# Reordering the chunks of the heads without a value group, with the softmax, transposes and mix of every head kept inside that head

A Trainium2 kernel in raw Bass, reviewed for correctness before it was run.

## The reference

~~~python
import math
import jax, jax.numpy as jnp
from jax import lax
import numpy as np
D_MODEL = 2048
BATCH = 1
SEQ = 256
DEPTH = 1
HEAD_DIM = 128
N_HEAD_SLOTS = 8
DILATED_GROUPS = ((128, 1), (512, 4), (2048, 16))
N_GROUPS = len(DILATED_GROUPS)
ATTN_WIDTH = N_HEAD_SLOTS * HEAD_DIM
POOL_WINDOWS = (2, 4, 8, 16)
N_POOL_GROUPS = len(POOL_WINDOWS)
POOL_WIDTH = D_MODEL // 2
POOL_GROUP = POOL_WIDTH // N_POOL_GROUPS
N_BRANCHES = 2
SPLIT_SIZES = (N_GROUPS * ATTN_WIDTH,
               N_GROUPS * ATTN_WIDTH,
               N_GROUPS * ATTN_WIDTH,
               ATTN_WIDTH,
               POOL_WIDTH,
               POOL_WIDTH,
               N_BRANCHES * D_MODEL)
IN_WIDTH = sum(SPLIT_SIZES)
DEEPNORM_ALPHA = (2.0 * DEPTH) ** 0.25
DEEPNORM_BETA = (8.0 * DEPTH) ** -0.25
LN_EPS = 1e-5
NEG_INF = -1e30
kernel_name = "hybrid_dilated_attn_pool_gated_deepnorm"
def layer_norm(x, gamma, beta):
    xf = x.astype(jnp.float32)
    mu = jnp.mean(xf, axis=-1, keepdims=True)
    var = jnp.mean(jnp.square(xf - mu), axis=-1, keepdims=True)
    y = (xf - mu) * lax.rsqrt(var + LN_EPS) * gamma.astype(jnp.float32) + beta.astype(jnp.float32)
    return y.astype(x.dtype)
def dilated_window_attention(q, k, v, window, dilation):
    B, S, H, hd = q.shape
    steps = window // dilation
    span = steps * dilation
    Sp = -(-S // span) * span
    L = Sp // dilation
    nb = L // steps
    def to_blocks(t):
        t = jnp.pad(t, ((0, 0), (0, Sp - S), (0, 0), (0, 0)))
        t = t.reshape(B, L, dilation, H, hd).transpose(0, 2, 1, 3, 4)
        return t.reshape(B, dilation, nb, steps, H, hd)
    def with_prev(t):
        prev = jnp.pad(t[:, :, :-1], ((0, 0), (0, 0), (1, 0), (0, 0), (0, 0), (0, 0)))
        return jnp.concatenate([prev, t], axis=3)
    qb = to_blocks(q)
    kb = with_prev(to_blocks(k))
    vb = with_prev(to_blocks(v))
    scores = jnp.einsum('brnqhd,brnkhd->brnhqk', qb, kb,
                        preferred_element_type=jnp.float32) * (hd ** -0.5)
    qi = np.arange(steps)[:, None]
    kj = np.arange(2 * steps)[None, :]
    dist = steps + qi - kj
    blk = np.arange(nb)[:, None, None]
    mask = (dist >= 0) & (dist <= steps) & ((blk > 0) | (kj >= steps))[...]
    scores = jnp.where(jnp.asarray(mask)[None, None, :, None], scores, NEG_INF)
    m = jnp.max(scores, axis=-1, keepdims=True)
    e = jnp.exp(scores - m)
    den = jnp.sum(e, axis=-1)
    o = jnp.einsum('brnhqk,brnkhd->brnqhd', e.astype(v.dtype), vb,
                   preferred_element_type=jnp.float32)
    o = o / jnp.transpose(den, (0, 1, 2, 4, 3))[..., None]
    lse = m[..., 0] + jnp.log(den)
    o = o.reshape(B, dilation, L, H, hd).transpose(0, 2, 1, 3, 4).reshape(B, Sp, H, hd)[:, :S]
    lse = jnp.transpose(lse, (0, 1, 2, 4, 3)).reshape(B, dilation, L, H)
    lse = lse.transpose(0, 2, 1, 3).reshape(B, Sp, H)[:, :S]
    return o, lse
def causal_pool_mixer(u, w_pool, pool_scale):
    B, S, _ = u.shape
    uf = u.astype(jnp.float32)
    c = jnp.concatenate([jnp.zeros((B, 1, POOL_WIDTH), jnp.float32), jnp.cumsum(uf, axis=1)], axis=1)
    hi = np.arange(1, S + 1)
    outs = []
    for g, w in enumerate(POOL_WINDOWS):
        lo = np.maximum(hi - w, 0)
        cnt = np.minimum(hi, w).astype(np.float32)
        sl = slice(g * POOL_GROUP, (g + 1) * POOL_GROUP)
        window_sum = jnp.take(c[..., sl], hi, axis=1) - jnp.take(c[..., sl], lo, axis=1)
        outs.append(window_sum / jnp.asarray(cnt)[None, :, None] - uf[..., sl])
    p = jnp.stack(outs, axis=2).astype(u.dtype)
    y = jnp.einsum('bsgc,gcd->bsgd', p, w_pool).reshape(B, S, POOL_WIDTH)
    return y * pool_scale
def hybrid_layer(x, w_in, b_gate, w_pool, pool_scale, w_proj_attn, w_proj_pool, w_out, ln_gamma, ln_beta):
    B, S, _ = x.shape
    h = jnp.einsum('bsd,de->bse', x, w_in)
    idx = list(np.cumsum(SPLIT_SIZES)[:-1])
    q, k, v, z_attn, u_pool, z_pool, g_pre = jnp.split(h, idx, axis=-1)
    q = q.reshape(B, S, N_GROUPS, N_HEAD_SLOTS, HEAD_DIM)
    k = k.reshape(B, S, N_GROUPS, N_HEAD_SLOTS, HEAD_DIM)
    v = v.reshape(B, S, N_GROUPS, N_HEAD_SLOTS, HEAD_DIM)
    outs, lses = [], []
    for g, (window, dilation) in enumerate(DILATED_GROUPS):
        o_g, lse_g = dilated_window_attention(q[:, :, g], k[:, :, g], v[:, :, g], window, dilation)
        outs.append(o_g)
        lses.append(lse_g)
    wts = jax.nn.softmax(jnp.stack(lses, axis=0), axis=0)
    o = jnp.sum(wts[..., None] * jnp.stack(outs, axis=0), axis=0).reshape(B, S, ATTN_WIDTH)
    y_attn = o.astype(x.dtype) * jax.nn.silu(z_attn)
    y_pool = causal_pool_mixer(u_pool, w_pool, pool_scale) * jax.nn.silu(z_pool)
    gates = jax.nn.sigmoid((g_pre + b_gate).astype(jnp.float32)).astype(x.dtype)
    g_attn, g_pool = jnp.split(gates, 2, axis=-1)
    merged = g_attn * jnp.einsum('bsc,cd->bsd', y_attn, w_proj_attn) \
        + g_pool * jnp.einsum('bsc,cd->bsd', y_pool, w_proj_pool)
    out = jnp.einsum('bsd,de->bse', merged, w_out)
    return layer_norm(DEEPNORM_ALPHA * x + out, ln_gamma, ln_beta)
def setup_inputs(seed: int = 0) -> dict:
    key = jax.random.key(seed)
    ks = jax.random.split(key, 11)
    f32 = jnp.float32
    x = jax.random.normal(ks[0], (BATCH, SEQ, D_MODEL), f32)
    w_in = jax.random.normal(ks[1], (DEPTH, D_MODEL, IN_WIDTH), f32) * D_MODEL ** -0.5
    b_gate = jax.random.normal(ks[2], (DEPTH, N_BRANCHES * D_MODEL), f32) * 0.02
    w_pool = jax.random.normal(ks[3], (DEPTH, N_POOL_GROUPS, POOL_GROUP, POOL_GROUP), f32) * POOL_GROUP ** -0.5
    pool_scale = 1.0 + 0.02 * jax.random.normal(ks[4], (DEPTH, POOL_WIDTH), f32)
    w_proj_attn = jax.random.normal(ks[5], (DEPTH, ATTN_WIDTH, D_MODEL), f32) * ATTN_WIDTH ** -0.5 * DEEPNORM_BETA
    w_proj_pool = jax.random.normal(ks[6], (DEPTH, POOL_WIDTH, D_MODEL), f32) * POOL_WIDTH ** -0.5 * DEEPNORM_BETA
    w_out = jax.random.normal(ks[7], (DEPTH, D_MODEL, D_MODEL), f32) * D_MODEL ** -0.5 * DEEPNORM_BETA
    ln_gamma = 1.0 + 0.02 * jax.random.normal(ks[8], (DEPTH, D_MODEL), f32)
    ln_beta = 0.02 * jax.random.normal(ks[9], (DEPTH, D_MODEL), f32)
    return {"x": x, "w_in": w_in, "b_gate": b_gate, "w_pool": w_pool, "pool_scale": pool_scale,
            "w_proj_attn": w_proj_attn, "w_proj_pool": w_proj_pool, "w_out": w_out,
            "ln_gamma": ln_gamma, "ln_beta": ln_beta}
def reference(x, w_in, b_gate, w_pool, pool_scale, w_proj_attn, w_proj_pool, w_out, ln_gamma, ln_beta):
    for layer in range(DEPTH):
        x = hybrid_layer(x, w_in[layer], b_gate[layer], w_pool[layer], pool_scale[layer],
                         w_proj_attn[layer], w_proj_pool[layer], w_out[layer],
                         ln_gamma[layer], ln_beta[layer])
    return x
_drawn_inputs = setup_inputs
def setup_inputs(seed=0):
    import zlib
    import numpy as np
    out = dict(_drawn_inputs(seed))
    spreads = {}
    factors = {'b_gate': 8.0,
     'pool_scale': 8.0,
     'w_proj_attn': 3.109,
     'ln_gamma': 2.862,
     'ln_beta': 2.783}
    for name, (base, spread) in spreads.items():
        noise = np.random.default_rng([zlib.crc32(name.encode()), seed]).standard_normal(out[name].shape)
        drawn = base * np.exp(spread * noise) if base else spread * noise
        out[name] = __import__('jax').numpy.asarray(drawn.astype(out[name].dtype))
    for name, factor in factors.items():
        out[name] = (out[name] * factor).astype(out[name].dtype)
    return out
~~~

## The kernel before

This version passed the check below.

Parts that the change does not touch are left out, as marked.

~~~python
from contextlib import ExitStack
import numpy as np
import concourse.bass as bass
from concourse import mybir
F32 = mybir.dt.float32
F32R = mybir.dt.float32r
ALU = mybir.AluOpType
ACT = mybir.ActivationFunctionType
P = 128
SEQ = 256
D_MODEL = 2048
HEADS = 8
HEAD_DIM = 128
DILATED = ((128, 1), (512, 4), (2048, 16))
GROUPS = len(DILATED)
POOL_WINDOWS = (2, 4, 8, 16)
POOL_GROUP = 256
POOL_WIDTH = D_MODEL // 2
POOL_TILES = POOL_WIDTH // P
POOL_STEPS = 4
POOL_COEFS = POOL_STEPS + 1
LN_EPS = 1e-5
ALPHA = 2.0 ** 0.25
SCALE = HEAD_DIM ** -0.5
NEG_INF = -1e30
TT = SEQ // P
KT = D_MODEL // P
OT = D_MODEL // P
HALF = KT // 2
CHUNK = KT * P
RING = 3
AHEAD = 2
WARM_UP = 8
KEEP_UP = 10
PIECES = tuple((k, k + 2) for k in range(0, KT, 2))
ABREAST = RING
SIDE_BY_SIDE = 5
BY_CHUNK = 3
APART = (ABREAST - 1, ABREAST)
PIECE_COLS = SEQ + ABREAST * P
A_STEPS = HEADS
B_STEPS, B_CHUNKS = 4, 12
QK, V_GROUP, V_CHUNKS, V_TILES = 2 * GROUPS, 4, 4, 6
A_BANKED = QK + 3
def groups_by(h):
    return -(-GROUPS * (h + 1) // V_GROUP)
def has_values(h):
    return groups_by(h) > groups_by(h - 1)
def a_chunks(h):
    return A_BANKED + V_CHUNKS * has_values(h)
def z_attn_at(h):
    return a_chunks(h) - 3
START = [sum(a_chunks(h) for h in range(before)) for before in range(A_STEPS + 1)]
POOL_MAP = START[A_STEPS]
BANKED = [A_BANKED * h + (j if j < QK else max(j - (a_chunks(h) - A_BANKED), QK))
          for h in range(A_STEPS) for j in range(a_chunks(h))]
MAP_ORDER = (2, 3, 0, 1)
def value_runs(group):
    first = group * V_GROUP % V_TILES
    fits = min(V_GROUP, V_TILES - first)
    runs = [(0, first, fits)] + ([(fits, 0, V_GROUP - fits)] if fits < V_GROUP else [])
    return [tuple(P * tile for tile in run) for run in runs]
B_FIRST = POOL_MAP + 1
C_FIRST = B_FIRST + B_STEPS * B_CHUNKS
CHUNKS = C_FIRST + OT
BLOCK = 512
ROWS = 5
BLOCKS = D_MODEL // BLOCK
BLOCK_CHUNKS = OT // BLOCKS
BLOCK_KT = KT // BLOCK_CHUNKS
FROM = 1
SCORES_AFTER, SOFTMAX_SUM, PT_AFTER, PT_SPLIT = 6, 7, 8, 9
VALUE_PARTS = [TT * sum(len(value_runs(g)) for g in range(before)) for before in range(groups_by(A_STEPS - 1) + 1)]
KEYS = SEQ + (GROUPS - 1) * P
PT_BANKS = 2
PAD = 16
LINE = 512
FIRST_TOGETHER, A_TOGETHER, B_TOGETHER = 2, 1, 1
assert all(dilation % TT == 0 for _, dilation in DILATED[1:])
TOKENS = np.arange(SEQ).reshape(P, TT).T.reshape(-1)
def banked(n, j):
    c = n + j
    return BANKED[c] if c < POOL_MAP else A_STEPS * A_BANKED + c - B_FIRST
def bank_of(n, j):
    c = n + j
    return BANKED[c] % 2 if c < POOL_MAP else c % 2
def banked_per(n):
    return B_CHUNKS
def layer_kernel(nc, first_d, x_d, stream_d, bias_d, scale_d, gamma_d, rows_d, row_kind_d, ident_d, mask_d,
                 coef_d, inv_d, beta_d, out_d):
    with ExitStack() as ctx:
        def sem(name):
            return ctx.enter_context(nc.semaphore(name))
        def psum(name, shape):
            return ctx.enter_context(nc.psum_tensor(name, shape, F32))
        arena = ctx.enter_context(nc.sbuf_tensor("arena", [P, 206 * 256], F32))
# ... lines 97 to 164 left out
        HALF_BLOCK = BLOCK // 2
# ... lines 166 to 218 left out
        N_CONSTS = 6
        CONSTS = 16 * N_CONSTS
# ... lines 221 to 242 left out
        def apart(j):
            return attn_ps[:, (j - APART[0]) * 512:(j - APART[0] + 1) * 512]
        def landed(eng, n, j, i, per):
            eng.wait_ge(raw_landed[(n + j) % RING], 16 * ((n + j) // RING) + i * (16 * per // RING))
        @block.sync
        def _(sp):
            def load(slot, chunk):
                sp.dma_start(w_raw[:, slot, :], stream_d[chunk, :, :]).then_inc(raw_landed[slot], 16)
            for q, (before, upto) in enumerate(PIECES):
                lies = slice(P * before * PIECE_COLS, P * upto * PIECE_COLS)
# ... lines 253 to 274 left out
        def _(pe):
            mm, turn = nc.tensor.matmul, nc.tensor.transpose
            def product(out, a_hi, a_lo, b_hi, b_lo, first=True, last=True):
                mm(out, a_hi, b_hi, start=first, stop=False)
                mm(out, a_hi, b_lo, start=False, stop=False)
                return mm(out, a_lo, b_hi, start=False, stop=last)
            def k_tiles(slot, ks, moving):
                for k in ks:
                    bank, tile, first, last = moving(k)
                    mm(bank, w_hi[:, slot, k * P:(k + 1) * P], tile.rearrange("p a s -> p (a s)"),
                       start=first, stop=False)
                for k in ks:
                    bank, tile, first, last = moving(k)
                    done = mm(bank[:, SEQ:2 * SEQ], w_lo[:, slot, k * P:(k + 1) * P], tile[:, 0, :],
                              start=False, stop=last)
                return done
            def chunk(n, j, i, per, moving, together=A_TOGETHER):
                slot = (n + j) % RING
                for half in range(2):
                    pe.wait_ge(lo_split, 2 * (n + j) + half + 1 + i * (2 * per))
                    for k in range(half * HALF, (half + 1) * HALF, together):
                        done = k_tiles(slot, range(k, k + together), moving)
                done.then_inc(chunk_done, 1)
            def next_bank(n, j, i):
                pe.wait_ge(proj_free, FROM + banked(n, j) + i * banked_per(n))
            def from_x(bank):
                return lambda k: (proj_ps[:, bank, :], xt[:, k, :, :], k == 0, k == KT - 1)
            def first_bank(n):
                return apart(n) if n in APART else proj_ps[:, n, :]
            def first_part(n, q):
                bank, ks = first_bank(n), range(*PIECES[q])
                pe.wait_ge(piece_hi_done, parts_done(n, q))
                for k in ks:
                    pe.wait_ge(x_lo_done, x_parts_done(k))
                    mm(bank, w_hi[:, n, k * P:(k + 1) * P], xt[:, k, :, :].rearrange("p a s -> p (a s)"),
                       start=(k == 0), stop=False)
                pe.wait_ge(piece_lo_done, parts_done(n, q))
                for k in ks:
                    done = mm(bank[:, SEQ:2 * SEQ], w_lo[:, n, k * P:(k + 1) * P], xt[:, k, 0, :],
                              start=False, stop=(k == KT - 1))
                return done
            def first_chunks():
# ... lines 317 to 319 left out
                for n in range(ABREAST):
                    for q in range(SIDE_BY_SIDE, len(PIECES)):
                        done = first_part(n, q)
                    done.then_inc(chunk_done, 1)
            def scores(i):
                pe.wait_ge(qk_split, i * (2 * GROUPS) + 2 * GROUPS)
                pe.wait_ge(pt_split, FROM + i * PT_BANKS)
                for t in range(TT):
                    q = slice(t * P, (t + 1) * P)
# ... lines 329 to 351 left out
            def values(c, i):
                group, n = groups_by(i) - 1, START[i] + QK + c
                if c == 0:
                    pe.wait_ge(v_split, FROM + VALUE_PARTS[group])
                for kk in range(BLOCK_KT):
                    k, cols = c * BLOCK_KT + kk, slice(kk * BLOCK, (kk + 1) * BLOCK)
                    if kk % 2 == 0:
                        pe.wait_ge(lo_split, 2 * n + kk // 2 + 1)
                    for t in range(TT):
                        tokens = slice(t * P, (t + 1) * P)
                        done = product(v_ps[t][:, :], xt[:, k, 0, tokens], xt[:, k, 1, tokens],
                                       w_hi[:, n % RING, cols], w_lo[:, n % RING, cols], k == 0, k == KT - 1)
                done.then_inc(chunk_done, 1)
            def mix(i):
                pe.wait_ge(pt_split, FROM + i * PT_BANKS + PT_BANKS)
                pe.wait_ge(v_split, FROM + VALUE_PARTS[groups_by(i)])
                pe.wait_ge(mixed_free, FROM + i)
                out = mixed_ps[:, :].rearrange("p (a q) -> p a q", a=2)
                tiles = [(0, 0)] + [(g, kt) for g in range(1, GROUPS) for kt in range(TT)] + [(0, 1)]
                for g, kt in tiles:
                    tile = (i * GROUPS + g) % V_TILES
                    v = slice(tile * P, (tile + 1) * P)
                    if g == 0:
                        queries, bank, cols = slice(0, SEQ), 0, slice(kt * SEQ, (kt + 1) * SEQ)
                    else:
                        queries, bank = slice(kt * P, (kt + 1) * P), 1
                        cols = slice((g - 1) * SEQ + kt * P, (g - 1) * SEQ + (kt + 1) * P)
                    mm(out[:, :, queries], v_hi[:, kt, v], pt[:, bank, :, cols],
                       start=(g, kt) == tiles[0], stop=False)
                    done = mm(out[:, 1, queries], v_lo[:, kt, v], pt[:, bank, 0, cols],
                              start=False, stop=(g, kt) == tiles[-1])
                done.then_inc(mixed_ready, 1)
            pe.wait_ge(zeros_ready, 1)
            for _ in range(WARM_UP):
                mm(mixed_ps[:, :], zeros[:, 0:P], zeros[:, :], start=True, stop=True)
            pe.sem_inc(chunk_done, FROM)
            def pool_map():
                pe.wait_ge(lo_split, 2 * POOL_MAP + 2)
                pe.wait_ge(pool_split, POOL_TILES)
                pe.wait_ge(v_split, FROM + VALUE_PARTS[-1])
                slot = POOL_MAP % RING
                for g in MAP_ORDER:
                    if g == 0:
                        pe.wait_ge(pt_split, FROM + A_STEPS * PT_BANKS)
                    for m in range(2):
                        for kk in range(2):
                            cols = slice((g * 2 + kk) * POOL_GROUP + m * P, (g * 2 + kk) * POOL_GROUP + (m + 1) * P)
                            last = product(attn_ps[:, g * 512 + m * SEQ:g * 512 + (m + 1) * SEQ],
                                           w_hi[:, slot, cols], w_lo[:, slot, cols],
                                           p_hi[:, 2 * g + kk, :], p_lo[:, 2 * g + kk, :],
                                           first=(kk == 0), last=(kk == 1))
                    last.then_inc(pool_ready if g != MAP_ORDER[-1] else chunk_done, 1)
            def head(i, first):
                for j in range(a_chunks(i)):
                    n = START[i] + j
                    if first and j < ABREAST:
                        if j == 0:
                            first_chunks()
                    elif QK <= j < z_attn_at(i):
                        values(j - QK, i)
                    elif first and j in APART:
                        chunk(n, 0, 0, 0, lambda k: (apart(ABREAST), xt[:, k, :, :], k == 0, k == KT - 1),
                              FIRST_TOGETHER)
                    else:
                        chunk(n, 0, 0, 0, from_x(bank_of(n, 0)), FIRST_TOGETHER if first and j < QK else A_TOGETHER)
                    if not (first and j < ABREAST):
                        next_bank(n, 0, 0)
                    if j == SCORES_AFTER:
                        scores(i)
                    if j == PT_AFTER:
                        turn_probs(i)
                    if j == 0 and i > 0 and not has_values(i - 1):
                        mix(i - 1)
            for i in range(A_STEPS):
                head(i, i == 0)
                if has_values(i):
                    mix(i)
            pool_map()
            mix(A_STEPS - 1)
            next_bank(B_FIRST, 0, 0)
            def from_y(k):
                bank, kk = k // HALF, k % HALF
                return (attn_ps[:, bank * 512:(bank + 1) * 512], (ya, yp)[bank][:, kk, :, :],
                        kk == 0, kk == HALF - 1)
            with pe.Fori(0, B_STEPS) as i:
                for j in range(B_CHUNKS):
                    bank = (B_FIRST + j) % 2
                    if j % 3 < 2:
                        chunk(B_FIRST, j, i, B_CHUNKS, from_x(bank), B_TOGETHER)
                    else:
                        pe.wait_ge(y_split, HEADS)
                        pe.wait_ge(yp_split, POOL_TILES // 2)
                        chunk(B_FIRST, j, i, B_CHUNKS, from_y, B_TOGETHER)
                    if j % 3 != 1:
                        next_bank(B_FIRST, j, i)
            def out_weights(n, part):
                return (last_hi, last_lo)[part][:, :] if n == CHUNKS - 1 else (w_hi, w_lo)[part][:, n % RING, :]
            def out_products(n, kk, t):
                c, k = (n - C_FIRST) // BLOCK_CHUNKS, (n - C_FIRST) % BLOCK_CHUNKS * BLOCK_KT + kk
# ... lines 451 to 456 left out
            for n in range(C_FIRST, CHUNKS - BLOCK_CHUNKS):
                if n == C_FIRST + BLOCK_CHUNKS - 1:
                    pe.wait_ge(merged_split, OT)
                for kk in range(BLOCK_KT):
                    if kk % 2 == 0:
                        pe.wait_ge(lo_split, 2 * n + kk // 2 + 1)
                    for t in range(TT):
                        done = out_products(n, kk, t)
                done.then_inc(chunk_done, 1)
            for n in range(CHUNKS - BLOCK_CHUNKS, CHUNKS):
                for kk in range(BLOCK_KT):
# ... lines 468 to 489 left out
        def _(act):
            activation = nc.scalar.activation
            def hi_part(slot, half):
                cols = slice(half * HALF * P, (half + 1) * HALF * P)
                activation(w_hi[:, slot, cols], w_raw[:, slot, cols], ACT.Copy).then_inc(hi_split, 1)
            def split_hi(n, j, i, per):
                landed(act, n, j, i, per)
                if n or j >= RING or per:
                    act.wait_ge(chunk_done, FROM + n + j - AHEAD + i * per)
                for half in range(2):
                    hi_part((n + j) % RING, half)
            def correction(n, j, i, per, pair=False, own_bank=False):
                act.wait_ge(chunk_done, FROM + n + j + 1 + i * per)
                if pair:
                    act.wait_ge(proj_free, FROM + banked(n, j) - 2 + i * banked_per(n))
                    activation(corr_pair[:, :, :], proj_pair[:, :, SEQ:2 * SEQ], ACT.Copy).then_inc(act_evac, 1)
                else:
                    b = bank_of(n, j)
                    source = (apart(n + j) if own_bank else proj_ps[:, b, :])[:, SEQ:2 * SEQ]
                    activation(corr[:, b, :], source, ACT.Copy).then_inc(act_evac, 1)
                act.wait_ge(proj_free, FROM + banked(n, j) + i * banked_per(n))
            for q, (before, upto) in enumerate(PIECES):
                act.wait_ge(piece_landed[q], 16)
                for k in x_parts_of(q):
                    activation(xt[:, k, 0, :], piece_x(q)[:, k.start - before:k.stop - before, :],
                               ACT.Copy).then_inc(x_hi_done, 1)
                for n in parts_of(q):
                    activation(w_hi[:, n, piece_cols(q)], piece_w(q)[:, n, :], ACT.Copy).then_inc(piece_hi_done, 1)
            act.sem_inc(hi_split, 2 * ABREAST)
            def exp_probs(i):
                act.wait_ge(max_ready, i + 1)
                for t in range(TT):
                    activation(s_sb[:, t, :], s_sb[:, t, :], ACT.Exp, bias=nmax[:, t:t + 1], scale=SCALE,
                               accum_out=den[:, t:t + 1]).then_inc(exp_done, 1)
            def v_hi_parts(i):
                act.wait_ge(chunk_done, FROM + START[i] + z_attn_at(i))
                for t in range(TT):
                    for source, dst, width in value_runs(groups_by(i) - 1):
                        activation(v_hi[:, t, dst:dst + width], v_ps[t][:, source:source + width],
                                   ACT.Copy).then_inc(v_hi_done, 1)
            def pt_hi_parts(i):
                for b in range(PT_BANKS):
                    act.wait_ge(pt_ready, i * PT_BANKS + b + 1)
                    activation(pt[:, b, 0, :], attn_ps[:, b * 512:(b + 1) * 512],
                               ACT.Copy).then_inc(pt_hi_done, 1)
            def head(i, first):
                for j in range(a_chunks(i)):
                    n = START[i] + j
                    if j == SOFTMAX_SUM:
                        exp_probs(i)
                    if j == PT_SPLIT:
                        pt_hi_parts(i)
                    if j == 0 and i > 0 and not has_values(i - 1):
                        pt_hi_parts(i - 1)
                    if not first or j > 0:
                        split_hi(n, AHEAD, 0, 0)
                    if j == z_attn_at(i) - 1 and has_values(i):
                        v_hi_parts(i)
                    if not QK <= j < z_attn_at(i):
                        correction(n, 0, 0, 0, own_bank=first and j in APART)
                    if j in (z_attn_at(i), z_attn_at(i) + 2):
                        act.wait_ge(proj_free, FROM + banked(n, 0) + 1)
                        z = int(j > z_attn_at(i))
                        activation(th_gate[:, z, :], gate_f[:, z, :], ACT.Tanh, scale=0.5).then_inc(tanh_done, 1)
                    if j == 0 and i > 0 and not has_values(i - 1):
                        mix_correction(i - 1)
            def mix_correction(i):
                act.wait_ge(mixed_ready, i + 1)
                activation(mixed_corr[:, :], mixed_ps[:, SEQ:2 * SEQ], ACT.Copy).then_inc(mixed_corr_done, 1)
            for i in range(A_STEPS):
                head(i, i == 0)
                if has_values(i):
                    mix_correction(i)
            pt_hi_parts(A_STEPS - 1)
            split_hi(POOL_MAP, AHEAD, 0, 0)
            act.wait_ge(chunk_done, FROM + POOL_MAP + 1)
            act.dma_start(res[:, :, :], x_d).then_inc(tail_landed, 16)
            mix_correction(A_STEPS - 1)
            for n, g in enumerate(MAP_ORDER):
                act.wait_ge(yp_f_ready, n + 1)
                activation(yp[:, 2 * g:2 * g + 2, 0, :],
                           yp_f[:, g % 2, :].rearrange("p (m s) -> p m s", m=2), ACT.Copy).then_inc(yp_hi_done, 1)
            act.wait_ge(bias_ready, 1)
            with act.Fori(0, B_STEPS) as i:
                for j in range(B_CHUNKS):
                    split_hi(B_FIRST, j + AHEAD, i, B_CHUNKS)
                    correction(B_FIRST, j, i, B_CHUNKS, pair=j % 3 == 2)
                    if j % 3 < 2:
                        act.wait_ge(proj_free, FROM + banked(B_FIRST, j) + 1 + i * B_CHUNKS)
                        activation(th_gate[:, j % 3, :], gate_f[:, j % 3, :], ACT.Tanh,
                                   bias=half_bias[:, bass.ds(i * 4 + ((j % 3) * OT + j // 3), 1)],
                                   scale=0.5).then_inc(tanh_done, 1)
            act.wait_ge(chunk_done, FROM + C_FIRST)
            act.dma_start(gamma[:, :], gamma_d).then_inc(tail_landed, 16)
            act.dma_start(beta[:, :], beta_d).then_inc(tail_landed, 16)
            act.dma_start(rows[0:ROWS, :], rows_d).then_inc(tail_landed, 16)
            act.dma_start(row_kind[0:ROWS, 0:2], row_kind_d).then_inc(tail_landed, 16)
            whole = (OT - AHEAD) // RING
            with act.Fori(0, whole) as i:
                for j in range(RING):
                    split_hi(C_FIRST, j + AHEAD, i, RING)
# ... lines 591 to 597 left out
            for t in range(TT):
                act.wait_ge(var_ready, t + 1)
                activation(rstd[:, t:t + 1], mv[:, t, 2:3], ACT.Sqrt).then_inc(std_ready, 1)
            act.wait_ge(row_turned, 1)
            activation(shift_rows[0:ROWS, 1, :], value_ps[0:ROWS, 0:P], ACT.Copy).then_inc(shift_rows_ready, 1)
        @block.vector
        def _(dve):
            tt, ts = nc.vector.tensor_tensor, nc.vector.tensor_scalar
            stt, copy = nc.vector.scalar_tensor_tensor, nc.vector.tensor_copy
            class Chain:
                count, per, i = 0, 0, 0
                def ready(self):
                    dve.wait_ge(vec, self.count + (self.i * self.per if self.per else 0))
                def add(self, ins):
                    ins.then_inc(vec, 1)
# ... lines 613 to 617 left out
            for counted in (proj_free, pt_split, v_split, mixed_free):
                dve.sem_inc(counted, FROM)
            def lo_part(slot, half):
                cols = slice(half * HALF * P, (half + 1) * HALF * P)
                tt(w_lo[:, slot, cols], w_raw[:, slot, cols], w_hi[:, slot, cols].bitcast(F32),
                   ALU.subtract).then_inc(lo_split, 1)
            def split_lo(n, j, i, per):
                slot = (n + j) % RING
                for half in range(2):
                    dve.wait_ge(hi_split, 2 * (n + j) + half + 1 + i * (2 * per))
                    lo_part(slot, half)
            def halves_summed(dst, n, j, i, own_bank=False):
                dve.wait_ge(act_evac, banked(n, j) + 1 + i * banked_per(n))
                source = (apart(n + j) if own_bank else proj_ps[:, bank_of(n, j), :])[:, 0:SEQ]
                tt(dst, source, corr[:, bank_of(n, j), :], ALU.add).then_inc(proj_free, 1)
            def freed(n, j, i):
                dve.wait_ge(proj_free, FROM + banked(n, j) + 1 + i * banked_per(n))
            nc.vector.memset(zeros[:, :].bitcast(F32), 0.0).then_inc(zeros_ready, 1)
            for q, (before, upto) in enumerate(PIECES):
# ... lines 637 to 647 left out
            chain.ready()
            def sigmoid(z, count, i, per):
                dve.wait_ge(tanh_done, count + i * per)
                chain.link(ts(gate[:, z, :], th_gate[:, z, :], 0.5, 0.5, ALU.mult, ALU.add))
            def masked_max(i):
# ... lines 653 to 668 left out
                chain.link(tt(smax[:, 0:TT], smax[:, 0:TT], smax[:, TT:2 * TT], ALU.max))
                ts(nmax[:, 0:2], smax[:, 0:2], -SCALE, None, ALU.mult).then_inc(max_ready, 1)
            def normalise(i):
                dve.wait_ge(exp_done, i * 2 + 2)
                chain.link(nc.vector.reciprocal(rden[:, 0:2], den[:, 0:2]))
                for t in range(TT):
                    ts(s_sb[:, t, :], s_sb[:, t, :], rden[:, t:t + 1], None, ALU.mult).then_inc(probs_ready, 1)
            def pool(h):
                src = u_pad
# ... lines 678 to 695 left out
            def split(src, parts, tile, signal):
                both = parts[:, bass.ds(tile, 1), :, :].rearrange("p a b s -> p (a b) s")
                chain.link(copy(both[:, 0, :], src))
                tt(both[:, 1, :], src, both[:, 0, :].bitcast(F32), ALU.subtract).then_inc(signal, 1)
            def pt_lo_parts(i):
                for b in range(PT_BANKS):
                    dve.wait_ge(pt_hi_done, i * PT_BANKS + b + 1)
                    tt(pt[:, b, 1, :], attn_ps[:, b * 512:(b + 1) * 512],
                       pt[:, b, 0, :].bitcast(F32), ALU.subtract).then_inc(pt_split, 1)
            def v_lo_parts(i):
                group = groups_by(i) - 1
                runs = value_runs(group)
                for t in range(TT):
                    dve.wait_ge(v_hi_done, VALUE_PARTS[group] + (t + 1) * len(runs))
                    for source, dst, width in runs:
                        tt(v_lo[:, t, dst:dst + width], v_ps[t][:, source:source + width],
                           v_hi[:, t, dst:dst + width].bitcast(F32), ALU.subtract).then_inc(v_split, 1)
            def head(i, first):
                z_attn = z_attn_at(i)
                for j in range(a_chunks(i)):
                    n = START[i] + j
                    if j == SOFTMAX_SUM:
                        normalise(i)
                    if j == PT_SPLIT:
                        pt_lo_parts(i)
                    if j == 0 and i > 0 and not has_values(i - 1):
                        pt_lo_parts(i - 1)
                    if j == z_attn + 2:
                        freed(n - 1, 0, 0)
                        pool(i)
                    if not first or j > 0:
                        split_lo(n, AHEAD, 0, 0)
                    if j < QK:
                        g = j // 2
                        hi, lo = ((q_hi[:, g, :], q_lo[:, g, :]), (keys[:, g, 0, :], keys[:, g, 1, :]))[j % 2]
                        halves_summed(qk_f[:, j % 2, :], n, 0, 0, own_bank=first and j in APART)
                        freed(n, 0, 0)
                        chain.link(copy(hi, qk_f[:, j % 2, :]))
                        tt(lo, qk_f[:, j % 2, :], hi.bitcast(F32),
                           ALU.subtract).then_inc(qk_split, 1)
                    if j == z_attn:
                        halves_summed(gate_f[:, 0, :], n, 0, 0)
                        sigmoid(0, 1, i, 2)
                        chain.add(tt(silu_za[:, :], gate_f[:, 0, :], gate[:, 0, :], ALU.mult))
                    if j == SCORES_AFTER:
                        masked_max(i)
                    if j == z_attn - 1 and has_values(i):
                        v_lo_parts(i)
                    if j == z_attn + 1:
                        dve.wait_ge(act_evac, banked(n, 0) + 1)
                        main, rest = (row.rearrange("p (a n) -> p a n", a=TT)
                                      for row in (proj_ps[:, bank_of(n, 0), 0:SEQ], corr[:, bank_of(n, 0), :]))
                        tt(in_halves(u_pad[:, PAD:PAD + SEQ]), main, rest, ALU.add).then_inc(proj_free, 1)
                    if j == z_attn + 2:
                        halves_summed(gate_f[:, 1, :], n, 0, 0)
                        sigmoid(1, 2, i, 2)
                        chain.add(stt(out=tile_of(szp, i), in0=gate_f[:, 1, :],
                                      scalar=pool_scale[:, bass.ds(i, 1)], in1=gate[:, 1, :],
                                      op0=ALU.mult, op1=ALU.mult))
                    if j == 0 and i > 0 and not has_values(i - 1):
                        gated_mix(i - 1)
            def gated_mix(i):
                dve.wait_ge(mixed_corr_done, i + 1)
                tt(mixed_f[:, :], mixed_ps[:, 0:SEQ], mixed_corr[:, :], ALU.add).then_inc(mixed_free, 1)
                dve.wait_ge(mixed_free, FROM + i + 1)
                chain.link(tt(mixed_f[:, :], mixed_f[:, :], silu_za[:, :], ALU.mult))
                split(mixed_f[:, :], ya, i, y_split)
            for i in range(A_STEPS):
                head(i, i == 0)
                if has_values(i):
                    gated_mix(i)
            pt_lo_parts(A_STEPS - 1)
            split_lo(POOL_MAP, AHEAD, 0, 0)
            ts(half_bias[:, :], gate_bias[:, :], 0.5, None, ALU.mult).then_inc(bias_ready, 1)
            gated_mix(A_STEPS - 1)
            for n, g in enumerate(MAP_ORDER):
                if n < len(MAP_ORDER) - 1:
                    dve.wait_ge(pool_ready, n + 1)
                else:
                    dve.wait_ge(chunk_done, FROM + POOL_MAP + 1)
                if n >= 2:
                    dve.wait_ge(yp_split, n - 1)
                tt(yp_f[:, g % 2, :], attn_ps[:, g * 512:(g + 1) * 512],
                   szp[:, 2 * g:2 * g + 2, :].rearrange("p a s -> p (a s)"), ALU.mult).then_inc(yp_f_ready, 1)
                if n % 2 == 1:
                    for before, b in ((n - 1, MAP_ORDER[n - 1]), (n, g)):
                        dve.wait_ge(yp_hi_done, before + 1)
                        tt(yp[:, 2 * b:2 * b + 2, 1, :], yp_f[:, b % 2, :].rearrange("p (m s) -> p m s", m=2),
                           yp[:, 2 * b:2 * b + 2, 0, :].bitcast(F32), ALU.subtract).then_inc(yp_split, 1)
            per_b = 4 * 5
            start_b = chain.count
            with dve.Fori(0, B_STEPS) as i:
                chain.i, chain.per = i, per_b
                for j in range(B_CHUNKS):
                    split_lo(B_FIRST, j + AHEAD, i, B_CHUNKS)
                    tanhs = 2 * A_STEPS + j // 3 * 2
                    if j % 3 < 2:
                        if j % 3 == 1:
                            sigmoid(0, tanhs + 1, i, 2 * B_STEPS)
                        halves_summed(gate_f[:, j % 3, :], B_FIRST, j, i)
                    else:
                        sigmoid(1, tanhs + 2, i, 2 * B_STEPS)
                        dve.wait_ge(act_evac, banked(B_FIRST, j) + 1 + i * B_CHUNKS)
                        tt(pair_f[:, :, :], proj_pair[:, :, 0:SEQ], corr_pair[:, :, :],
# ... lines 800 to 827 left out
            def variance(t):
                chain.ready()
                chain.link(nc.vector.bn_aggr(mv[:, t, 0:2], stats[:, t, 0:BLOCKS + t, :].rearrange("p a s -> p (a s)")))
                ts(mv[:, t, 2:3], mv[:, t, 1:2], LN_EPS, None, ALU.add).then_inc(var_ready, 1)
            def token_rstd(t):
                dve.wait_ge(std_ready, t + 1)
# ... lines 834 to 859 left out
            for e in range(OT - 1):
                if e + AHEAD < OT - 1:
                    split_lo(C_FIRST, e + AHEAD, 0, 0)
                if e + AHEAD == OT - 1:
                    for half in range(2):
                        cols = slice(half * HALF * P, (half + 1) * HALF * P)
                        dve.wait_ge(hi_split, 2 * (CHUNKS - 1) + half + 1)
                        tt(last_lo[:, cols], w_raw[:, (CHUNKS - 1) % RING, cols], last_hi[:, cols].bitcast(F32),
                           ALU.subtract).then_inc(lo_split, 1)
                if e % BLOCK_CHUNKS == BLOCK_CHUNKS - 1:
                    c = e // BLOCK_CHUNKS
                    dve.wait_ge(chunk_done, FROM + C_FIRST + e + 1)
                    dve.wait_ge(tail_landed, 16 * 5)
                    for t in range(TT):
# ... lines 874 to 912 left out
def _pool_tables():
    coef = np.zeros((POOL_TILES, POOL_COEFS), np.float32)
    inv = np.zeros((POOL_TILES, PAD), np.float32)
    for tile in range(POOL_TILES):
        w = POOL_WINDOWS[tile * P // POOL_GROUP]
        coef[tile, :int(np.log2(w))] = 1.0
        coef[tile, POOL_STEPS] = 1.0 / w
        inv[tile] = 1.0 / np.minimum(np.arange(1, PAD + 1), w).astype(np.float32)
    return (np.ascontiguousarray(np.broadcast_to(coef.reshape(1, -1), (P, POOL_TILES * POOL_COEFS))),
            np.ascontiguousarray(np.broadcast_to(inv.reshape(1, POOL_TILES, PAD), (P, POOL_TILES, PAD))))
def _tiles(w):
    k, n = w.shape
    return w.reshape(k // P, P, n // P, P).transpose(2, 1, 0, 3)
def _stream(w_in, w_pool, w_proj_attn, w_proj_pool, w_out):
    cols = _tiles(w_in)
    qkv = GROUPS * HEADS
    z_attn, u_pool, z_pool = 3 * qkv, 3 * qkv + HEADS, 3 * qkv + HEADS + POOL_TILES
    gates = z_pool + POOL_TILES
    stream = np.empty((CHUNKS, P, CHUNK), np.float32)
    n = 0
    for h in range(HEADS):
        order = [part * qkv + g * HEADS + h for g in range(GROUPS) for part in range(2)]
        order += [None] * (a_chunks(h) - A_BANKED) + [z_attn + h, u_pool + h, z_pool + h]
        for j, tile in enumerate(order):
            if tile is not None:
                stream[n + j] = cols[tile].reshape(P, CHUNK)
        if has_values(h):
            group = range(V_GROUP * (groups_by(h) - 1), V_GROUP * groups_by(h))
            values = cols[[2 * qkv + tile % GROUPS * HEADS + tile // GROUPS for tile in group]]
            values = values.transpose(1, 2, 0, 3).reshape(P, V_CHUNKS, CHUNK)
            stream[n + QK:n + QK + V_CHUNKS] = values.transpose(1, 0, 2)
        n += a_chunks(h)
    stream[n] = w_pool.reshape(4, 2, P, POOL_GROUP).transpose(2, 0, 1, 3).reshape(P, CHUNK)
    n += 1
    attn, pool = _tiles(w_proj_attn), _tiles(w_proj_pool)
    last = w_out.reshape(BLOCK_CHUNKS, BLOCK_KT, P, BLOCKS, BLOCK).transpose(3, 0, 2, 1, 4)
    for d in range(OT):
        stream[n] = cols[gates + d].reshape(P, CHUNK)
        stream[n + 1] = cols[gates + OT + d].reshape(P, CHUNK)
        stream[n + 2] = np.concatenate([attn[d], pool[d]], axis=1).reshape(P, CHUNK)
        n += 3
    stream[n:] = last.reshape(OT, P, CHUNK)
    return stream
def _first(xt, stream):
# ... lines 957 to 959 left out
def kernel(x, w_in, b_gate, w_pool, pool_scale, w_proj_attn, w_proj_pool, w_out, ln_gamma, ln_beta):
# ... lines 961 to 985 left out
    args = [nc.dram_tensor(k, v.shape, mybir.dt.from_np(v.dtype), kind="ExternalInput").ap()
            for k, v in arrays.items()]
    args.append(nc.dram_tensor("out_rows", (TT, P, D_MODEL), F32, kind="ExternalOutput").ap())
# ... lines 989 to 994 left out
~~~

## The change

Heads 3 and 7 load no value group, so their probability split and mix used to spill into the next head. The change streams u_pool and z_pool before z_attn in those heads and starts the scores between the two halves of the first of these chunks. The probabilities are turned just before the z_attn chunk in every head. Each head can then finish its own mix, and the pool map can run its groups in natural order.

~~~diff
--- before.py
+++ after.py
@@ -48,14 +48,19 @@
     return groups_by(h) > groups_by(h - 1)
 def a_chunks(h):
     return A_BANKED + V_CHUNKS * has_values(h)
 def z_attn_at(h):
-    return a_chunks(h) - 3
+    return QK + V_CHUNKS if has_values(h) else QK + 2
+def u_pool_at(h):
+    return z_attn_at(h) + 1 if has_values(h) else QK
+def z_pool_at(h):
+    return u_pool_at(h) + 1
+def turns_at(h):
+    return z_attn_at(h) - 1
 START = [sum(a_chunks(h) for h in range(before)) for before in range(A_STEPS + 1)]
 POOL_MAP = START[A_STEPS]
 BANKED = [A_BANKED * h + (j if j < QK else max(j - (a_chunks(h) - A_BANKED), QK))
           for h in range(A_STEPS) for j in range(a_chunks(h))]
-MAP_ORDER = (2, 3, 0, 1)
 def value_runs(group):
     first = group * V_GROUP % V_TILES
     fits = min(V_GROUP, V_TILES - first)
     runs = [(0, first, fits)] + ([(fits, 0, V_GROUP - fits)] if fits < V_GROUP else [])
@@ -68,9 +73,9 @@
 BLOCKS = D_MODEL // BLOCK
 BLOCK_CHUNKS = OT // BLOCKS
 BLOCK_KT = KT // BLOCK_CHUNKS
 FROM = 1
-SCORES_AFTER, SOFTMAX_SUM, PT_AFTER, PT_SPLIT = 6, 7, 8, 9
+SCORES_AFTER, SOFTMAX_SUM = QK, QK + 1
 VALUE_PARTS = [TT * sum(len(value_runs(g)) for g in range(before)) for before in range(groups_by(A_STEPS - 1) + 1)]
 KEYS = SEQ + (GROUPS - 1) * P
 PT_BANKS = 2
 PAD = 16
@@ -287,14 +292,16 @@
                     bank, tile, first, last = moving(k)
                     done = mm(bank[:, SEQ:2 * SEQ], w_lo[:, slot, k * P:(k + 1) * P], tile[:, 0, :],
                               start=False, stop=last)
                 return done
-            def chunk(n, j, i, per, moving, together=A_TOGETHER):
+            def chunk(n, j, i, per, moving, together=A_TOGETHER, between=None):
                 slot = (n + j) % RING
                 for half in range(2):
                     pe.wait_ge(lo_split, 2 * (n + j) + half + 1 + i * (2 * per))
                     for k in range(half * HALF, (half + 1) * HALF, together):
                         done = k_tiles(slot, range(k, k + together), moving)
+                    if half == 0 and between is not None:
+                        between()
                 done.then_inc(chunk_done, 1)
             def next_bank(n, j, i):
                 pe.wait_ge(proj_free, FROM + banked(n, j) + i * banked_per(n))
             def from_x(bank):
@@ -387,21 +394,20 @@
             pe.sem_inc(chunk_done, FROM)
             def pool_map():
                 pe.wait_ge(lo_split, 2 * POOL_MAP + 2)
                 pe.wait_ge(pool_split, POOL_TILES)
+                pe.wait_ge(pt_split, FROM + A_STEPS * PT_BANKS)
                 pe.wait_ge(v_split, FROM + VALUE_PARTS[-1])
                 slot = POOL_MAP % RING
-                for g in MAP_ORDER:
-                    if g == 0:
-                        pe.wait_ge(pt_split, FROM + A_STEPS * PT_BANKS)
+                for g in range(POOL_TILES // 2):
                     for m in range(2):
                         for kk in range(2):
                             cols = slice((g * 2 + kk) * POOL_GROUP + m * P, (g * 2 + kk) * POOL_GROUP + (m + 1) * P)
                             last = product(attn_ps[:, g * 512 + m * SEQ:g * 512 + (m + 1) * SEQ],
                                            w_hi[:, slot, cols], w_lo[:, slot, cols],
                                            p_hi[:, 2 * g + kk, :], p_lo[:, 2 * g + kk, :],
                                            first=(kk == 0), last=(kk == 1))
-                    last.then_inc(pool_ready if g != MAP_ORDER[-1] else chunk_done, 1)
+                    last.then_inc(pool_ready if g < POOL_TILES // 2 - 1 else chunk_done, 1)
             def head(i, first):
                 for j in range(a_chunks(i)):
                     n = START[i] + j
                     if first and j < ABREAST:
@@ -412,21 +418,20 @@
                     elif first and j in APART:
                         chunk(n, 0, 0, 0, lambda k: (apart(ABREAST), xt[:, k, :, :], k == 0, k == KT - 1),
                               FIRST_TOGETHER)
                     else:
-                        chunk(n, 0, 0, 0, from_x(bank_of(n, 0)), FIRST_TOGETHER if first and j < QK else A_TOGETHER)
+                        chunk(n, 0, 0, 0, from_x(bank_of(n, 0)), FIRST_TOGETHER if first and j < QK else A_TOGETHER,
+                              (lambda: scores(i)) if j == SCORES_AFTER else None)
                     if not (first and j < ABREAST):
                         next_bank(n, 0, 0)
-                    if j == SCORES_AFTER:
+                    if j == SCORES_AFTER and has_values(i):
                         scores(i)
-                    if j == PT_AFTER:
+                    if j == turns_at(i):
                         turn_probs(i)
-                    if j == 0 and i > 0 and not has_values(i - 1):
-                        mix(i - 1)
-            for i in range(A_STEPS):
+            for i in range(A_STEPS - 1):
                 head(i, i == 0)
-                if has_values(i):
-                    mix(i)
+                mix(i)
+            head(A_STEPS - 1, False)
             pool_map()
             mix(A_STEPS - 1)
             next_bank(B_FIRST, 0, 0)
             def from_y(k):
@@ -536,38 +541,33 @@
                 for j in range(a_chunks(i)):
                     n = START[i] + j
                     if j == SOFTMAX_SUM:
                         exp_probs(i)
-                    if j == PT_SPLIT:
+                    if j == turns_at(i) + 1:
                         pt_hi_parts(i)
-                    if j == 0 and i > 0 and not has_values(i - 1):
-                        pt_hi_parts(i - 1)
                     if not first or j > 0:
                         split_hi(n, AHEAD, 0, 0)
                     if j == z_attn_at(i) - 1 and has_values(i):
                         v_hi_parts(i)
-                    if not QK <= j < z_attn_at(i):
+                    if j < QK or j >= QK + V_CHUNKS * has_values(i):
                         correction(n, 0, 0, 0, own_bank=first and j in APART)
-                    if j in (z_attn_at(i), z_attn_at(i) + 2):
+                    if j in (z_attn_at(i), z_pool_at(i)):
                         act.wait_ge(proj_free, FROM + banked(n, 0) + 1)
-                        z = int(j > z_attn_at(i))
+                        z = int(j == z_pool_at(i))
                         activation(th_gate[:, z, :], gate_f[:, z, :], ACT.Tanh, scale=0.5).then_inc(tanh_done, 1)
-                    if j == 0 and i > 0 and not has_values(i - 1):
-                        mix_correction(i - 1)
             def mix_correction(i):
                 act.wait_ge(mixed_ready, i + 1)
                 activation(mixed_corr[:, :], mixed_ps[:, SEQ:2 * SEQ], ACT.Copy).then_inc(mixed_corr_done, 1)
-            for i in range(A_STEPS):
+            for i in range(A_STEPS - 1):
                 head(i, i == 0)
-                if has_values(i):
-                    mix_correction(i)
-            pt_hi_parts(A_STEPS - 1)
+                mix_correction(i)
+            head(A_STEPS - 1, False)
             split_hi(POOL_MAP, AHEAD, 0, 0)
             act.wait_ge(chunk_done, FROM + POOL_MAP + 1)
             act.dma_start(res[:, :, :], x_d).then_inc(tail_landed, 16)
             mix_correction(A_STEPS - 1)
-            for n, g in enumerate(MAP_ORDER):
-                act.wait_ge(yp_f_ready, n + 1)
+            for g in range(POOL_TILES // 2):
+                act.wait_ge(yp_f_ready, g + 1)
                 activation(yp[:, 2 * g:2 * g + 2, 0, :],
                            yp_f[:, g % 2, :].rearrange("p (m s) -> p m s", m=2), ACT.Copy).then_inc(yp_hi_done, 1)
             act.wait_ge(bias_ready, 1)
             with act.Fori(0, B_STEPS) as i:
@@ -710,18 +710,16 @@
                     for source, dst, width in runs:
                         tt(v_lo[:, t, dst:dst + width], v_ps[t][:, source:source + width],
                            v_hi[:, t, dst:dst + width].bitcast(F32), ALU.subtract).then_inc(v_split, 1)
             def head(i, first):
-                z_attn = z_attn_at(i)
+                z_attn, u_pool, z_pool = z_attn_at(i), u_pool_at(i), z_pool_at(i)
                 for j in range(a_chunks(i)):
                     n = START[i] + j
                     if j == SOFTMAX_SUM:
                         normalise(i)
-                    if j == PT_SPLIT:
+                    if j == turns_at(i) + 1:
                         pt_lo_parts(i)
-                    if j == 0 and i > 0 and not has_values(i - 1):
-                        pt_lo_parts(i - 1)
-                    if j == z_attn + 2:
+                    if j == z_pool:
                         freed(n - 1, 0, 0)
                         pool(i)
                     if not first or j > 0:
                         split_lo(n, AHEAD, 0, 0)
@@ -734,53 +732,51 @@
                         tt(lo, qk_f[:, j % 2, :], hi.bitcast(F32),
                            ALU.subtract).then_inc(qk_split, 1)
                     if j == z_attn:
                         halves_summed(gate_f[:, 0, :], n, 0, 0)
-                        sigmoid(0, 1, i, 2)
+                        sigmoid(0, 1 + (z_attn > z_pool), i, 2)
                         chain.add(tt(silu_za[:, :], gate_f[:, 0, :], gate[:, 0, :], ALU.mult))
                     if j == SCORES_AFTER:
                         masked_max(i)
                     if j == z_attn - 1 and has_values(i):
                         v_lo_parts(i)
-                    if j == z_attn + 1:
+                    if j == u_pool:
                         dve.wait_ge(act_evac, banked(n, 0) + 1)
                         main, rest = (row.rearrange("p (a n) -> p a n", a=TT)
                                       for row in (proj_ps[:, bank_of(n, 0), 0:SEQ], corr[:, bank_of(n, 0), :]))
                         tt(in_halves(u_pad[:, PAD:PAD + SEQ]), main, rest, ALU.add).then_inc(proj_free, 1)
-                    if j == z_attn + 2:
+                    if j == z_pool:
                         halves_summed(gate_f[:, 1, :], n, 0, 0)
-                        sigmoid(1, 2, i, 2)
+                        sigmoid(1, 1 + (z_pool > z_attn), i, 2)
                         chain.add(stt(out=tile_of(szp, i), in0=gate_f[:, 1, :],
                                       scalar=pool_scale[:, bass.ds(i, 1)], in1=gate[:, 1, :],
                                       op0=ALU.mult, op1=ALU.mult))
-                    if j == 0 and i > 0 and not has_values(i - 1):
-                        gated_mix(i - 1)
             def gated_mix(i):
                 dve.wait_ge(mixed_corr_done, i + 1)
                 tt(mixed_f[:, :], mixed_ps[:, 0:SEQ], mixed_corr[:, :], ALU.add).then_inc(mixed_free, 1)
                 dve.wait_ge(mixed_free, FROM + i + 1)
                 chain.link(tt(mixed_f[:, :], mixed_f[:, :], silu_za[:, :], ALU.mult))
                 split(mixed_f[:, :], ya, i, y_split)
-            for i in range(A_STEPS):
+            for i in range(A_STEPS - 1):
                 head(i, i == 0)
-                if has_values(i):
-                    gated_mix(i)
-            pt_lo_parts(A_STEPS - 1)
+                gated_mix(i)
+            head(A_STEPS - 1, False)
             split_lo(POOL_MAP, AHEAD, 0, 0)
             ts(half_bias[:, :], gate_bias[:, :], 0.5, None, ALU.mult).then_inc(bias_ready, 1)
             gated_mix(A_STEPS - 1)
-            for n, g in enumerate(MAP_ORDER):
-                if n < len(MAP_ORDER) - 1:
-                    dve.wait_ge(pool_ready, n + 1)
+            chain.per = 0
+            for g in range(POOL_TILES // 2):
+                if g < POOL_TILES // 2 - 1:
+                    dve.wait_ge(pool_ready, g + 1)
                 else:
                     dve.wait_ge(chunk_done, FROM + POOL_MAP + 1)
-                if n >= 2:
-                    dve.wait_ge(yp_split, n - 1)
+                if g >= 2:
+                    dve.wait_ge(yp_split, g - 1)
                 tt(yp_f[:, g % 2, :], attn_ps[:, g * 512:(g + 1) * 512],
                    szp[:, 2 * g:2 * g + 2, :].rearrange("p a s -> p (a s)"), ALU.mult).then_inc(yp_f_ready, 1)
-                if n % 2 == 1:
-                    for before, b in ((n - 1, MAP_ORDER[n - 1]), (n, g)):
-                        dve.wait_ge(yp_hi_done, before + 1)
+                if g % 2 == 1:
+                    for b in (g - 1, g):
+                        dve.wait_ge(yp_hi_done, b + 1)
                         tt(yp[:, 2 * b:2 * b + 2, 1, :], yp_f[:, b % 2, :].rearrange("p (m s) -> p m s", m=2),
                            yp[:, 2 * b:2 * b + 2, 0, :].bitcast(F32), ALU.subtract).then_inc(yp_split, 1)
             per_b = 4 * 5
             start_b = chain.count
@@ -931,9 +927,10 @@
     stream = np.empty((CHUNKS, P, CHUNK), np.float32)
     n = 0
     for h in range(HEADS):
         order = [part * qkv + g * HEADS + h for g in range(GROUPS) for part in range(2)]
-        order += [None] * (a_chunks(h) - A_BANKED) + [z_attn + h, u_pool + h, z_pool + h]
+        order += [None] * (a_chunks(h) - len(order))
+        order[z_attn_at(h)], order[u_pool_at(h)], order[z_pool_at(h)] = z_attn + h, u_pool + h, z_pool + h
         for j, tile in enumerate(order):
             if tile is not None:
                 stream[n + j] = cols[tile].reshape(P, CHUNK)
         if has_values(h):
~~~

## The check

The check is the build for the chip, then a run in the instruction-level simulator with its race detector on. The run must end, and the outputs must be finite and agree with the reference within bounds. The ways it can end:

A. it passes
B. a data race: two accesses to the same memory (SBUF, PSUM or DRAM) that nothing orders, a PSUM bank conflict among them
C. a semaphore race: a wait that different increments can meet, or an increment or clear that is not ordered with a wait and can change what the wait sees
D. deadlock or hang: instructions wait on each other for ever, whether the build finds the cycle, the simulator stops, or the run times out
E. NaN or inf turns up in an output or on the way
F. wrong values: finite, but they differ from the reference by more than the check allows
G. a read of memory that was never written or still holds another tile's data, or an access out of bounds
H. the build refuses the kernel: no space, an operand or instruction that the hardware rules do not allow, or a check of the builder such as low-precision accumulation
I. the chip stops the program with an error

## The review, before the run

**Layout.** `has_values` is false for heads 3 and 7 only. There `a_chunks` is 9, and the new positions are `u_pool_at` = 6, `z_pool_at` = 7, `z_attn_at` = 8 and `turns_at` = 7. Heads with values keep 10, 11, 12 and turn after chunk 9. `START` is 0, 13, 26, 39, 48, 61, 74, 87, and `POOL_MAP` is 96. `_stream` places the tiles by the same functions, so the weights arrive in that order.

**Who decides that a chunk is a value chunk (least trusted).** `z_attn_at(i)` used to equal QK in a head without values, so `QK <= j < z_attn_at(i)` was an empty range there. It is now 8.
- ACT's test was rewritten to `j < QK or j >= QK + V_CHUNKS * has_values(i)`.
- The PE test `elif QK <= j < z_attn_at(i): values(j - QK, i)` lies between two hunks and is unchanged. In head 3 it now takes j = 6 and j = 7.

Consequences on PE in head 3:
- j = 6 runs `values(0, 3)` on the u_pool weights, n = 45. Its waits are already met: `v_split` by `mix(2)`, and `lo_split` by earlier splits. It increments `chunk_done` to 47.
- The `chunk(...)` call carrying `(lambda: scores(i)) if j == SCORES_AFTER else None` is in the final `else`, so it is not reached.
- The other call, `if j == SCORES_AFTER and has_values(i)`, is false. `scores(3)` is therefore never issued.

**Tracing the engines from there.**
- DVE at j = 6 does `split_lo`, then `masked_max(3)`, before the u_pool add. The body of `masked_max` is partly omitted, but it reads scores that only PE produces, so it must wait for a fourth round of score signals. PE has given three.
- ACT at j = 6 passes `correction` because `chunk_done` is 47. It copies the old contents of proj bank 1, then stops at j = 7 in `exp_probs`: `max_ready` needs 4 and stays at 3.
- PE at j = 7 runs `values(1, 3)`, n = 46; `lo_split` has reached 94, which is enough. Then `next_bank` wants `proj_free` >= 1 + 34 = 35, and the count is 34. The missing increment is the DVE u_pool add, behind `masked_max`. Past that, `turn_probs(3)` would need probabilities that never come.

All three engines wait on each other.

**Does something else fire earlier?**
- The stray value products write `v_ps` after `mix(2)` waited for `VALUE_PARTS[3]`, so the ACT and DVE reads of group 2 are ordered before them.
- The stray ACT copy reads a bank that was written before and that PE is not writing. `corr[:, 1, :]` was already consumed, by the previous `proj_free` wait. It is stale data, with no race and no unwritten read.

**Heads 0 to 2.**
- Scores still follow value chunk 6.
- Normalise at j = 7 precedes the split for chunk 9, which PE reaches after chunks 7 and 8; there is no cycle.
- `turn_probs` after chunk 9 meets `pt_hi_parts` and `pt_lo_parts` at j = 10.
- `mix(i)` still waits for `pt_split` and `v_split`.

**Other changed parts, safe on reading.**
- Tanh order: in heads 3 and 7 ACT does z_pool first, and `1 + (z_attn > z_pool)` gives counts 1 and 2 to match.
- `freed(n - 1, 0, 0)` at z_pool names the u_pool chunk in both layouts.
- `silu_za` is written and consumed in one head.
- `pool_map` waits for `pt_split` of all eight heads before any bank; `pool_ready` gets three increments and the last group goes to `chunk_done`, matching the DVE loop.
- `yp_f[:, g % 2, :]` is reused only after `yp_split` >= g - 1.
- No shape or dtype changes, and numerics are untouched.

Chances: A 2%, B 2%, C 1%, D 91%, E 0.5%, F 2%, G 1%, H 0.4%, I 0.1%.

Forecast: D

## The result

The version deadlocked.

~~~text
DeadlockException: Deadlock detected!
simulate(): machine quiescent with 9 timeline(s) still parked — deadlock:
  core 0 I-1953: parked on SemWait { wait: SyncWait { sync_type: semaphore, id: 123, ant_name: Some("proj_free"), wait_mode: sem_ge_imm, wait_value: Some(35), wait_reg: None }, receive_overhead_ns: 12 }
  core 0 I-5139: parked on DeviceAcquire { device: Engine { engine: Activation, component: WAIT_STAGE }, role: OTHER, parts: DeviceParts { mask: 65535, mode: 0 } }
  core 0 I-5139: parked on SemWait { wait: SyncWait { sync_type: semaphore, id: 127, ant_name: Some("max_ready"), wait_mode: sem_ge_imm, wait_value: Some(4), wait_reg: None }, receive_overhead_ns: 8 }
  core 0 I-5140: parked on DeviceAcquire { device: Engine { engine: Activation, component: WAIT_STAGE }, role: OTHER, parts: DeviceParts { mask: 65535, mode: 0 } }
  core 0 I-5142: parked on DeviceAcquire { device: Engine { engine: Activation, component: WAIT_STAGE }, role: OTHER, parts: DeviceParts { mask: 65535, mode: 0 } }
  core 0 I-6394: parked on SemWait { wait: SyncWait { sync_type: semaphore, id: 126, ant_name: Some("scores_ready"), wait_mode: sem_ge_imm, wait_value: Some(4), wait_reg: None }, receive_overhead_ns: 11 }
  core 0 I-7576: parked on SemWait { wait: SyncWait { sync_type: semaphore, id: 96, ant_name: Some("barrier_Pool_Activation_PE_DVE_SP_gather"), wait_mode: sem_ge_imm, wait_value: Some(4), wait_reg: None }, receive_overhead_ns: 8 }
  core 0 I-7579: parked on SemWait { wait: SyncWait { sync_type: semaphore, id: 119, ant_name: Some("lo_split"), wait_mode: sem_ge_reg, wait_value: None, wait_reg: Some("SP_tmp_138") }, receive_overhead_ns: 0 }
  Core 0: DVE waits for PE, PE waits for DVE.
  The program has branches, so an instruction said to be still to come may never run.
  Core 0: DVE is stuck at I-6394 (EventSemaphore, just before kernel.py:655): scores_ready (Sem126) is 3 and must be >= 4. PE I-2265 (Matmult, kernel.py:285) would add 1, but comes 291 instructions after I-1953, where PE is stuck; 2 more instructions would add to it.
  Core 0: PE is stuck at I-1953 (EventSemaphore, just before kernel.py:351): proj_free (Sem123) is 34 and must be >= 35. DVE I-6407 (TensorTensor, kernel.py:746) would add 1, but comes 13 instructions after I-6394, where DVE is stuck; 50 more instructions would add to it.
  Core 0: ACT is stuck at I-5139 (Activation, kernel.py:527): max_ready (Sem127) is 3 and must be >= 4. DVE I-6405 (TensorScalarPtr, kernel.py:670) would add 1, but comes 12 instructions after I-6394, where DVE is stuck; 4 more instructions would add to it.
[cut]
~~~

## The repair

A later version passed the same check. Against the failing version:

~~~diff
--- before.py
+++ after.py
@@ -407,19 +407,19 @@
                                            p_hi[:, 2 * g + kk, :], p_lo[:, 2 * g + kk, :],
                                            first=(kk == 0), last=(kk == 1))
                     last.then_inc(pool_ready if g < POOL_TILES // 2 - 1 else chunk_done, 1)
             def head(i, first):
                 for j in range(a_chunks(i)):
                     n = START[i] + j
                     if first and j < ABREAST:
                         if j == 0:
                             first_chunks()
-                    elif QK <= j < z_attn_at(i):
+                    elif QK <= j < QK + V_CHUNKS * has_values(i):
                         values(j - QK, i)
                     elif first and j in APART:
                         chunk(n, 0, 0, 0, lambda k: (apart(ABREAST), xt[:, k, :, :], k == 0, k == KT - 1),
                               FIRST_TOGETHER)
                     else:
                         chunk(n, 0, 0, 0, from_x(bank_of(n, 0)), FIRST_TOGETHER if first and j < QK else A_TOGETHER,
                               (lambda: scores(i)) if j == SCORES_AFTER else None)
                     if not (first and j < ABREAST):
                         next_bank(n, 0, 0)
~~~

## Why

The fault is one range test in PE's `head`, which the change left as it was:

`elif QK <= j < z_attn_at(i):` followed by `values(j - QK, i)`

Before the change, `z_attn_at(h)` was `a_chunks(h) - 3`. That is 6 = QK in a head without values, so the range was empty there. The change returns `QK + 2` for such a head, because u_pool and z_pool now come first. The range then holds j = 6 and j = 7.

Head 3 is the first head without values. `START[3]` is 39, so these are chunks 45 and 46.

**PE, in code order**
- At j = 6 PE runs `values(0, 3)` in place of the u_pool chunk. The branch that carries `(lambda: scores(i)) if j == SCORES_AFTER else None` is the final `else`, so it is skipped.
- `if j == SCORES_AFTER and has_values(i):` is false, so `scores(3)` is nowhere in PE's program.
- At j = 7 PE runs `values(1, 3)` and then `next_bank(46, 0, 0)`. `BANKED[46]` is 27 + 7 = 34, so the wait is `proj_free` >= 35.
- The count is 1 from `sem_inc`, 27 from heads 0 to 2, and 6 from the QK chunks of head 3. That makes 34, and PE stops at I-1953.

**DVE, in code order**
- At j = 6 the call `masked_max(i)` comes after `split_lo` and before the u_pool add, and needs `scores_ready` >= 4. Three heads have given 3, so DVE stops at I-6394.
- The u_pool add, which increments `proj_free`, stands below it at `if j == u_pool:`. The tool places it (I-6407) 13 instructions later.

DVE waits for a `scores_ready` increment that PE would next give only after I-1953. PE waits at I-1953 for an increment that DVE gives only after I-6394. ACT waits at j = 7 in `exp_probs(3)` for `max_ready` >= 4, which DVE gives after I-6394. ACT is held by the cycle and is not part of it.

The tool's counts confirm the missing scores. `scores_ready` stands at 3 and has I-2265 and 2 more increments still to come, so PE holds 6 for eight heads. Heads 3 and 7 lack theirs. `max_ready` stands at 3 and has I-6405 and 4 more to come, which makes 8.

**The repair.** It is the single line `elif QK <= j < QK + V_CHUNKS * has_values(i):`. In heads 3 and 7 the range is 6 to 6, hence empty, so j = 6 and 7 fall to `chunk(...)`. The u_pool and z_pool products reach `proj_ps` again, and the `between` lambda issues `scores(i)` after the first half. In heads with values the bound is 10, which equals `z_attn_at`, so nothing changes there.

This cures the fault, because it restores the missing work and no wait was weakened. Supplying the scores alone, with the range left as it was, would still leave u_pool and z_pool unprojected in those heads; not run.

The repair touches nothing else in the change. The new stream order, the tanh counts, `turns_at` and the natural-order `pool_map` are therefore not at fault in themselves, though the new order is what moved `z_attn_at`, and they passed as written. `chain.per = 0` is not at fault either.

The evidence does not show the bodies of `scores`, `masked_max` and `turn_probs`, which are left out in whole or part. Head 7 was never reached in the failing run.

## On a chip

A chip would hang as well: PE and DVE would each wait on a semaphore that only the other raises later in its own stream. The Trainium skill's page "Debugging Trainium Hangs" lists an unsatisfiable set of semaphore waits as a cause of kernel hangs, with the execute ending in `NRT_TIMEOUT` or status 1204. This rests on that page and on the code; nothing was run on a chip.

## The review in hindsight

The review found the fault and its letter. The deciding step was comparing the rewritten ACT test, `j < QK or j >= QK + V_CHUNKS * has_values(i)`, with the PE test between two hunks that the change did not touch. It then put the new value 8 of `z_attn_at(3)` into that PE test. The stopping points it worked out, `proj_free` 34 against 35, `max_ready` 3 against 4, and a fourth round of scores that never comes, are the ones the tool printed.

One statement is too strong: "All three engines wait on each other." By the tool, "DVE waits for PE, PE waits for DVE". ACT only waits for DVE's `max_ready`, and nothing in the cycle waits for ACT. ACT had already done the `correction` of chunk 45, whose `act_evac` the u_pool add needs. The review's own trace says as much, so separating the cycle from its followers needed no further evidence.

## What to carry to other kernels

When a helper such as a chunk position changes meaning, search every engine's program for every use of it, including the lines between hunks that the diff leaves alone. A range bound that used to be empty for some case can come alive and swallow the branch that holds new work. Then count, for each engine and each trip, how many rounds of a signal are produced and how many are awaited. In this kernel six rounds of scores stood against eight.
